# A change to a kernel

A Trainium2 kernel in Tile for eight cores. Each change is traced through the code before it is run; then its result is given, and at the end why.

## The inputs

From the reference program:

~~~python
D_MODEL = 1024
BATCH = 1
SEQ = 1024
DEPTH = 1
GRID_W = 64
CTX_LEN = 256
CHUNK = 64
EPS = 1e-6
NEG_BIG = -1e30
ML_HEADS = 4
ML_QK = D_MODEL // 8
ML_V = D_MODEL // 4
GLA_HEADS = 4
GLA_QK = D_MODEL // 8
GLA_V = D_MODEL // 4
GLA_RANK = 16
GLA_TAU = 16.0
CONV_K = 3
N_GROUPS = 4
EXPERTS_PER_GROUP = 4
N_EXPERTS = N_GROUPS * EXPERTS_PER_GROUP
TOP_K = 2
D_EXPERT = D_MODEL // 2
MOE_BLOCK = 128
ML_QK_W = ML_HEADS * ML_QK
ML_V_W = ML_HEADS * ML_V
GLA_QK_W = GLA_HEADS * GLA_QK
GLA_V_W = GLA_HEADS * GLA_V
IN_SIZES = (ML_QK_W, ML_QK_W, ML_V_W, ML_V_W, 4 * ML_HEADS,
            GLA_QK_W, GLA_QK_W, GLA_V_W, GLA_V_W, 2 * GLA_RANK,
            D_MODEL, D_MODEL)
IN_WIDTH = sum(IN_SIZES)
kernel_name = 'hybrid_mlstm_gla_hmoe_dit'
_drawn_inputs = setup_float32
def setup_float32(seed: int = 0) -> dict:
    key = jax.random.key(0)
    ks = jax.random.split(key, 26)
    def nrm(k, shape, scale):
        return jax.random.normal(k, shape, jnp.float32) * scale
    L = DEPTH
    d = D_MODEL
    inv = d ** -0.5
    gate_offset = jnp.array([0.0, 3.0], jnp.float32)[None, None, :, None]
    return {
        'x': nrm(ks[0], (BATCH, SEQ, d), 1.0),
        'c': nrm(ks[1], (BATCH, d), 1.0),
        'ctx': nrm(ks[2], (BATCH, CTX_LEN, d), 1.0),
        'c_ctx': nrm(ks[3], (d,), 1.0),
        'w_mod': nrm(ks[4], (L, d, 6 * d), 0.5 * inv),
        'b_mod': nrm(ks[5], (L, 6 * d), 0.01),
        'g_norm1': 1.0 + nrm(ks[6], (L, d), 0.1),
        'w_in': nrm(ks[7], (L, d, IN_WIDTH), inv),
        'ml_conv': nrm(ks[8], (L, CONV_K, CONV_K, 2 * ML_QK_W), 1.0 / CONV_K),
        'ml_conv_b': nrm(ks[9], (L, 2 * ML_QK_W), 0.01),
        'b_mgate': (nrm(ks[10], (L, 2, 2, ML_HEADS), 0.1) + gate_offset).reshape(L, 4 * ML_HEADS),
        'ml_norm': 1.0 + nrm(ks[11], (L, ML_V_W), 0.1),
        'gla_w2': nrm(ks[12], (L, 2, GLA_RANK, GLA_QK_W), GLA_RANK ** -0.5),
        'gla_b2': nrm(ks[13], (L, 2, GLA_QK_W), 0.01),
        'gla_norm': 1.0 + nrm(ks[14], (L, GLA_V_W), 0.1),
        'w_proj_m': nrm(ks[15], (L, ML_V_W, d), ML_V_W ** -0.5),
        'w_proj_g': nrm(ks[16], (L, GLA_V_W, d), GLA_V_W ** -0.5),
        'w_out': nrm(ks[17], (L, d, d), inv),
        'g_norm2': 1.0 + nrm(ks[18], (L, d), 0.1),
        'w_grp': nrm(ks[19], (L, d, N_GROUPS), inv),
        'b_grp': nrm(ks[20], (L, N_GROUPS), 0.01),
        'w_rexp': nrm(ks[21], (L, d, N_EXPERTS), inv),
        'b_rexp': nrm(ks[22], (L, N_EXPERTS), 0.01),
        'w_up': nrm(ks[23], (L, N_EXPERTS, d, 2 * D_EXPERT), inv),
        'w_down': nrm(ks[24], (L, N_EXPERTS, D_EXPERT, d), D_EXPERT ** -0.5),
        'g_final': 1.0 + nrm(ks[25], (d,), 0.1),
    }
def setup_float32(seed=0):
    import zlib
    import numpy as np
    out = dict(_drawn_inputs(seed))
    spreads = {}
    factors = {'ctx': 4.483,
     'c_ctx': 6.714,
     'b_mod': 4.567,
     'ml_conv_b': 23.532,
     'ml_norm': 4.913,
     'gla_w2': 2.827,
     'gla_b2': 27.295,
     'gla_norm': 4.153,
     'b_grp': 36.402,
     'b_rexp': 33.886}
    for name, (base, spread) in spreads.items():
        noise = np.random.default_rng([zlib.crc32(name.encode()), seed]).standard_normal(out[name].shape)
        drawn = base * np.exp(spread * noise) if base else spread * noise
        out[name] = __import__('jax').numpy.asarray(drawn.astype(out[name].dtype))
    for name, factor in factors.items():
        out[name] = (out[name] * factor).astype(out[name].dtype)
    return out
def setup_inputs():
    return {k: jnp.asarray(v).astype(jnp.bfloat16) for k, v in setup_float32(0).items()}
~~~

## The kernel

This version passes the check below. Parts that the changes do not touch are left out, as marked.

~~~python
import math
import concourse.bass as bass
from concourse import mybir
from concourse.kernels.custom_comms.mesh import tile_mesh_allgather_device
from concourse.kernels.custom_comms.operand import DstId, remote_transfer
from concourse.libnrt import PhysicalAddress, get_dma_mask_from_physical, logical_to_physical_core_id
F32 = mybir.dt.float32
BF = mybir.dt.bfloat16
ACT = mybir.ActivationFunctionType
ALU = mybir.AluOpType
AX = mybir.AxisListType
ds = bass.ds
GROUPS = [list(range(8))]
EPS = 1e-6
QSCALE = 128.0 ** -0.5
NEG = -1e30
def rank_address(arm, r):
    base = arm.logical - arm.logical % 8
    return PhysicalAddress.from_phys(logical_to_physical_core_id(base + r, arm.node_id_4), arm.node_id_4)
def engine_split(arm):
    legal = [get_dma_mask_from_physical(arm.pa.phys, rank_address(arm, r).phys) for r in range(8)]
    free, out = 0xFFFF, [0] * 8
    for r in sorted(range(8), key=lambda r: bin(legal[r]).count("1")):
        engines = [b for b in range(16) if (legal[r] & free) >> b & 1][:2]
        assert len(engines) == 2, legal
        out[r] = sum(1 << b for b in engines)
        free &= ~out[r]
    return out
def input_shard_spec():
    return {}
def kernel(tc, ins, outs):
    nc = tc.nc
    V, S, G, T, Y = nc.vector, nc.scalar, nc.gpsimd, nc.tensor, nc.sync
# ... lines 34 to 37 left out
    hf = pid % 2
    def dbg(name, ap):
        hook = globals().get("DBG")
        if hook is not None:
            hook(nc, name, ap)
    def bc(ap, n):
        return ap.unsqueeze(ap.ndim if hasattr(ap, "ndim") else len(ap.shape)).to_broadcast(list(ap.shape) + [n])
    from contextlib import ExitStack
    with ExitStack() as es:
# ... lines 47 to 53 left out
        def pa(shape, dt=F32):
            return psA.tile(shape, dt, name="pa")
        def pb(shape, dt=F32):
            return psB.tile(shape, dt, name="pb")
        def pc(shape, dt=F32):
            return psC.tile(shape, dt, name="pc")
        early = es1.enter_context(tc.sbuf_pool(name="early", bufs=1))
        xo = big.tile([128, 1024], BF, name="xo")
        Y.dma_start(out=xo[:], in_=ins["x"][0][ds(pid * 128, 128), :])
        rows = cst.tile([60, 128], BF, name="rows")
        Y.dma_start(out=rows[0:8, :], in_=ins["c"][0, :].rearrange("(k p) -> k p", p=128))
        Y.dma_start(out=rows[8:16, :], in_=ins["c_ctx"][:].rearrange("(k p) -> k p", p=128))
        wmod = early.tile([128, 8, 256], BF, name="wmod")
        wm_src = ins["w_mod"][0].rearrange("(k p) n -> p k n", p=128)
        Y.dma_start(out=wmod[:], in_=wm_src[:, :, ds(pid * 256, 256)])
        xc = early.tile([32, 1024], BF, name="xc")
        S.dma_start(out=xc[:], in_=ins["ctx"][0][ds(pid * 32, 32), :])
# ... lines 71 to 73 left out
        S.dma_start(out=rows[16:24, :], in_=ins["g_norm1"][0, :].rearrange("(k p) -> k p", p=128))
        cb = ins["ml_conv_b"][0, :].rearrange("(j n) -> j n", j=2)
        cw = ins["ml_conv"][0].rearrange("a b n -> (a b) n")
        G.dma_start(out=rows[30:32, :], in_=cb[:, ds(hd * 128, 128)])
        G.dma_start(out=rows[32:41, :], in_=cw[:, ds(hd * 128, 128)])
        G.dma_start(out=rows[41:50, :], in_=cw[:, ds(hd * 128 + 512, 128)])
        G.dma_start(out=rows[52:60, :], in_=ins["g_norm2"][0, :].rearrange("(k p) -> k p", p=128))
        G.dma_start(out=rows[50:52, :], in_=ins["gla_b2"][0][:, ds(hd * 128, 128)])
        W = hw.tile([128, 8, 1312], BF, name="W")
# ... lines 83 to 87 left out
        bg = big.tile([128, 1], BF, name="bg")
# ... lines 89 to 91 left out
        wx = big.tile([128, 8, 97], BF, name="wx")
        V.memset(wx[:], 0.0)
        qkp = big.tile([128, 2, 18 * 66 + 258], BF, name="qkp")
        V.memset(qkp[:], 0.0)
        def load_W2():
            Y.dma_start(out=W[:, :, 256:512], in_=win[:, :, ds(base + hd * 256 + 1024, 256)])
            Y.dma_start(out=W[:, :, 512:768], in_=win[:, :, ds(base + hd * 256 + 2048, 256)])
        wr = cst.tile([128, 8, 20], BF, name="wr")
        br = cst.tile([128, 20], BF, name="br")
        g2b = cst.tile([128, 1024], BF, name="g2b")
        gfb = cst.tile([128, 1024], BF, name="gfb")
        wpm = big.tile([128, 8, 1024], BF, name="wpm")
        up_src = ins["w_up"][0].rearrange("(g j) (k p) (s f c) -> g j p k s f c", j=4, p=128, s=2, f=2)
        dn_src = ins["w_down"][0].rearrange("(g j) (f k p) n -> g j f p k n", j=4, f=2, p=128)
        hdram = nc.dram_tensor("hdram", [1024, 1024], BF)
        ydram = nc.dram_tensor("ydram", [1024, 1024], BF)
        zrow = cst.tile([128, 256], BF, name="zrow")
        V.memset(zrow[:], 0.0)
        def late_loads():
            S.copy(out=wpm[0:1, 0, 0:1], in_=vsb[0:1, 4, 0:1])
            Y.dma_start(out=wpm[:], in_=ins["w_proj_m"][0].rearrange("(k p) n -> p k n", p=128))
            Y.dma_start(out=wr[:, :, 0:4], in_=ins["w_grp"][0].rearrange("(k p) n -> p k n", p=128))
            Y.dma_start(out=wr[:, :, 4:20], in_=ins["w_rexp"][0].rearrange("(k p) n -> p k n", p=128))
            Y.dma_start(out=br[:, 0:4], in_=ins["b_grp"][0:1, :].to_broadcast([128, 4]))
            Y.dma_start(out=br[:, 4:20], in_=ins["b_rexp"][0:1, :].to_broadcast([128, 16]))
            Y.dma_start(out=g2b[:], in_=ins["g_norm2"][0:1, :].to_broadcast([128, 1024]))
            Y.dma_start(out=gfb[:], in_=ins["g_final"][:].unsqueeze(0).to_broadcast([128, 1024]))
            Y.dma_start(out=ydram[:, :].rearrange("(p c) (a d) -> p (c a) d", p=128, d=256), in_=zrow[:].unsqueeze(1).to_broadcast([128, 32, 256]))
        onesf = cst.tile([128, 128], F32, name="onesf")
        G.memset(onesf[:], 1.0)
        idf = cst.tile([128, 128], F32, name="idf")
        G.affine_select(out=idf[:], in_=onesf[:], pattern=[[1, 128]], compare_op=ALU.is_equal, fill=0.0, base=0, channel_multiplier=-1)
        idb = cst.tile([128, 128], BF, name="idb")
        V.tensor_copy(out=idb[:], in_=idf[:])
        mhalf = cst.tile([128, 16], F32, name="mhalf")
        G.memset(mhalf[:], -0.5)
        oneb = cst.tile([128, 128], BF, name="oneb")
        G.memset(oneb[:], 1.0)
        utri = cst.tile([128, 128], BF, name="utri")
        G.affine_select(out=utri[:], in_=oneb[:], pattern=[[1, 128]], compare_op=ALU.is_gt, fill=0.0, base=0, channel_multiplier=-1)
        ios = cst.tile([128, 128], BF, name="ios")
        G.iota(ios[:], pattern=[[1, 128]], base=0, channel_multiplier=0, allow_small_or_imprecise_dtypes=True)
        iob = cst.tile([128, 16], F32, name="iob")
        G.iota(iob[:], pattern=[[1, 16]], base=0, channel_multiplier=0, allow_small_or_imprecise_dtypes=True)
        iop = cst.tile([128, 1], F32, name="iop")
        G.iota(iop[:], pattern=[[0, 1]], base=0, channel_multiplier=1, allow_small_or_imprecise_dtypes=True)
        thr = cst.tile([128, 8], F32, name="thr")
        G.iota(thr[:], pattern=[[128, 8]], base=0, channel_multiplier=0, allow_small_or_imprecise_dtypes=True)
        desc4 = cst.tile([128, 16], F32, name="desc4")
        G.iota(desc4[:], pattern=[[-1, 16]], base=16, channel_multiplier=0, allow_small_or_imprecise_dtypes=True)
        iob128 = cst.tile([128, 16], F32, name="iob128")
        G.iota(iob128[:], pattern=[[128, 16]], base=8192, channel_multiplier=0, allow_small_or_imprecise_dtypes=True)
        cum = cst.tile([128, 33], F32, name="cum")
# ... lines 145 to 147 left out
        cols = cst.tile([128, 64], F32, name="cols")
        V.tensor_copy(out=cols[:, 0:60], in_=pcols[:, 0:60])
        cth = cst.tile([128, 16], F32, name="cth")
        S.activation(out=cth[:], in_=cols[:, 0:16], func=ACT.Tanh, scale=0.5)
        V.scalar_tensor_tensor(out=cth[:], in0=cth[:], scalar=1.0, in1=cols[:, 0:16], op0=ALU.add, op1=ALU.mult)
        cs = cst.tile([128, 2, 8], BF, name="cs")
        V.tensor_scalar(out=cs[:].rearrange("p a b -> p (a b)"), in0=cth[:], scalar1=0.5, scalar2=None, op0=ALU.mult)
        ss = cst.tile([128, 2], F32, name="ss")
        rs = cst.tile([128, 2], F32, name="rs")
        xn = early.tile([128, 1024], BF, name="xn")
        cn = early.tile([32, 1024], BF, name="cn")
        hsend = early.tile([128, 8, 160], BF, name="hsend")
        V.scalar_tensor_tensor(out=xn[:], in0=xo[:], scalar=1.0, in1=xo[:], op0=ALU.mult, op1=ALU.mult, accum_out=ss[:, 0:1])
        V.scalar_tensor_tensor(out=cn[:], in0=xc[:], scalar=1.0, in1=xc[:], op0=ALU.mult, op1=ALU.mult, accum_out=ss[0:32, 1:2])
# ... lines 162 to 168 left out
        V.tensor_copy(out=hsend[:, :, 0:128], in_=pt[:])
# ... lines 170 to 172 left out
        V.tensor_copy(out=hsend[:, :, 128:160], in_=pt[:])
        hT0 = early.tile([128, 8, 8, 160], BF, name="hT0")
        tile_mesh_allgather_device(tc, hT0[:].rearrange("p r k t -> p r (k t)"), hsend[:].rearrange("p k t -> p (k t)"), "R p f -> S p R f", replica_groups=GROUPS, stream="h")
        def mod_part(wm, nv):
            pm = pb([128, 2, 2])
            for b in range(2):
                for k in range(8):
                    T.matmul(pm[:, b, 0:nv], lhsT=wm[:, k, b * 128:(b + 1) * 128], rhs=cs[:, 0:nv, k], start=(k == 0), stop=(k == 7))
            return pm
        mine1 = cst.tile([128, 2, 2], F32, name="mine1")
        ev1 = cst.tile([128, 8, 4], F32, name="ev1")
        pm = mod_part(wmod, 2)
        V.tensor_tensor(out=mine1[:], in0=pm[:], in1=bc(cols[:, 24:26], 2), op=ALU.add)
        tile_mesh_allgather_device(tc, ev1[:], mine1[:].rearrange("p a b -> p (a b)"), "R p f -> S p R f", replica_groups=GROUPS, stream="m")
        sh1 = cst.tile([128, 2, 8], F32, name="sh1")
        A1 = cst.tile([128, 2, 8], F32, name="A1")
# ... lines 189 to 192 left out
        hT = hw.tile([128, 8, 1280], BF, name="hT")
# ... lines 194 to 199 left out
        V.tensor_copy(out=W[0:1, 0, 256:257], in_=hT0[0:1, 0, 0, 0:1])
        load_W2()
        mine2 = cst.tile([128, 2, 2], F32, name="mine2")
        ev2 = cst.tile([128, 8, 4], F32, name="ev2")
        SEG = [(0, 256), (256, 512), (768, 512)]
        vsb = big.tile([128, 10, 260], BF, name="vsb")
        G.memset(vsb[:, :, 256:260], 1.0)
        gate = big.tile([128, 8, 256], BF, name="gate")
        pay = big.tile([128, 8, 256], BF, name="pay")
        paym = big.tile([128, 8, 512], BF, name="paym")
        rcv = big.tile([128, 8, 256], BF, name="rcv")
        rcvm = big.tile([128, 4, 512], BF, name="rcvm")
        hss = cst.tile([128, 2, 8], F32, name="hss")
# ... lines 213 to 215 left out
        def mod2():
            for p in range(2):
                pm = mod_part(wmod2[:, p, :, :], 1)
                V.tensor_tensor(out=mine2[:, p, :], in0=pm[:, :, 0], in1=cols[:, 26 + 2 * p:28 + 2 * p], op=ALU.add)
        es1.close()
        def proj_T(lhs, si):
            s0, sn = SEG[si]
            pt = pa([128, 512])
            for k in range(8):
                l = lhs(k)
                T.matmul(pt[0:l.shape[-1], 0:sn], lhsT=l, rhs=hT[:, k, s0:s0 + sn], start=(k == 0), stop=(k == 7))
            return pt
        def proj_vo(c):
            pt = pa([128, 512])
            n = 256 if c < 2 else 512
            for k in range(8):
                T.matmul(pt[:, 0:n], lhsT=hT[:, k, c * 128:(c + 1) * 128], rhs=W[:, k, 256:256 + n], start=(k == 0), stop=(k == 7))
            S.copy(out=vsb[:, c, 0:256], in_=pt[:, 0:256])
            return pt
        def proj_mg(c):
            pt = pa([128, 512])
            for k in range(8):
                T.matmul(pt[:], lhsT=hT[:, k, (c + 2) * 128:(c + 3) * 128], rhs=W[:, k, 800:1312], start=(k == 0), stop=(k == 7))
            S.activation(out=paym[:, c, :], in_=pt[:], func=ACT.Tanh, scale=0.5)
        wout = hT[:].rearrange("p k t -> p (k t)")[:, 0:8192].rearrange("p (k n) -> p k n", n=1024)
        wpg = W[:].rearrange("p k t -> p (k t)")[:, 0:8192].rearrange("p (k n) -> p k n", n=1024)
        def load_proj():
            Y.dma_start(out=wpg, in_=ins["w_proj_g"][0].rearrange("(k p) n -> p k n", p=128))
            Y.dma_start(out=wout, in_=ins["w_out"][0].rearrange("(k p) n -> p k n", p=128))
        def fin_sq(c, h, aw):
            jk = aw.tile([128, 256], BF, name="jk2", bufs=1)
            S.activation(out=jk[:], in_=h, func=ACT.Square, accum_out=hss[:, 0, c:c + 1])
        def fin_rs(c):
            V.tensor_scalar(out=hss[:, 1, c:c + 1], in0=hss[:, 0, c:c + 1], scalar1=1.0 / 256, scalar2=EPS, op0=ALU.mult, op1=ALU.add)
            G.tensor_tensor(out=hss[:, 1, c:c + 1], in0=hss[:, 1, c:c + 1], in1=mhalf[:, 0:1], op=ALU.pow)
        def fin_gate(c, h, aw):
            y = aw.tile([128, 256], BF, name="yrow")
            V.scalar_tensor_tensor(out=y[:], in0=h, scalar=hss[:, 1, c:c + 1], in1=gate[:, c, :], op0=ALU.mult, op1=ALU.mult)
            return y
        def fin_send(c, y):
            pt = pb([128, 2, 128], BF)
            for b in range(2):
                T.transpose(pt[:, b, :], y[:, b * 128:(b + 1) * 128], idb[:])
            S.copy(out=pay[:, c, :].rearrange("p (b t) -> p b t", t=128), in_=pt[:])
        READY = {5: (3, 4), 6: (2, 5), 7: (1, 6), 8: (0, 7)}
        class OutPipe:
            def __init__(self, aw):
                self.aw, self.q, self.t = aw, [], 0
            def step(self, c=None, h=None):
                t, q = self.t, self.q
                if c is not None:
# ... lines 267 to 276 left out
            def flush(self):
                for _ in range(3):
                    self.step()
        def mlstm():
            ar = tc.sbuf_pool(name="arm", bufs=1)
            aw = tc.sbuf_pool(name="armw", bufs=3)
            with ar as ar, aw as aw:
                nrm = ar.tile([128, 256], BF, name="nrm")
# ... lines 285 to 287 left out
                nrh = ar.tile([128, 256], BF, name="nrh")
# ... lines 289 to 291 left out
                dgs = ar.tile([128, 18, 128], BF, name="dgs")
                for i in range(18):
                    V.tensor_scalar(out=dgs[:, i, :], in0=idb[:], scalar1=cols[:, 32 + i:33 + i], scalar2=None, op0=ALU.mult)
                gi = ar.tile([33, 1280], F32, name="gi")
                lf = ar.tile([33, 1280], F32, name="lf")
                af = ar.tile([33, 1280], F32, name="af")
                Fc = ar.tile([33, 1280], F32, name="Fc")
                M = ar.tile([33, 1280], F32, name="M")
                R = ar.tile([97, 1280], F32, name="R")
                for t_ in (gi, lf, af, R):
                    G.memset(t_[:], 0.0)
                def scan_pos(s0, sn):
                    return (256 - s0 - sn) if s0 < 256 else (256 + 1280 - s0 - sn)
                def bview(row, s0, sn):
                    p0 = scan_pos(s0, sn)
                    return row[32:33, p0:p0 + sn][:, ::-1]
# ... lines 308 to 343 left out
                qk = ar.tile([128, 2, 1280], BF, name="qk")
# ... lines 345 to 359 left out
                colt = {nm: ar.tile([128, 2, 10], F32, name="col" + nm) for nm in ("g", "wu", "enm")}
# ... lines 361 to 373 left out
                lnq = ar.tile([128, 1], F32, name="lnq")
                G.memset(lnq[:], math.log(QSCALE))
                ends = ar.tile([128, 2, 10], F32, name="ends")
                prev = ar.tile([128, 2, 10], F32, name="prev")
                dec = ar.tile([128, 2, 10], F32, name="dec")
                D = ar.tile([128, 2, 8, 128], BF, name="D")
                wq = ar.tile([128, 2, 8, 128], BF, name="wq")
                for d in range(2):
# ... lines 382 to 397 left out
                    for hf in range(2):
                        ps3 = pts[1 + hf][:].rearrange("p (c t) -> p c t", t=128)
                        aD = aw.tile([128, 4, 128], F32, name="aD")
# ... lines 401 to 404 left out
                        aW = aw.tile([128, 4, 128], F32, name="aW")
# ... lines 406 to 409 left out
                kw = ar.tile([128, 2, 10, 128], BF, name="kw")
# ... lines 411 to 419 left out
                P = dgs[:].rearrange("p a b -> p (a b)")[:, 0:2048].rearrange("p (d c t) -> p d c t", d=2, c=8)
# ... lines 421 to 428 left out
                def vo(c):
                    pt = proj_vo(c)
                    if c >= 2:
                        tg = aw.tile([128, 256], BF, name="tg")
                        S.activation(out=tg[:], in_=pt[:, 256:512], func=ACT.Tanh, scale=0.5)
                        V.scalar_tensor_tensor(out=gate[:, c - 2, :], in0=tg[:], scalar=1.0, in1=nrh[:], op0=ALU.add, op1=ALU.mult)
                Cb = ar.tile([128, 2, 8, 257], BF, name="Cb")
                orders = [list(range(10)), [1, 0] + list(range(9, 1, -1))]
                Cs = ar.tile([128, 2, 257], F32, name="Cs")
# ... lines 438 to 440 left out
                rd = ar.tile([128, 2, 8], F32, name="rd")
                def dens(cs):
                    den = pb([128, 2, 8])
                    for c in cs:
                        for d in range(2):
                            T.matmul(den[:, d, c:c + 1], lhsT=P[:, d, c, :], rhs=vsb[:, 2 + c, 256:257], start=True, stop=False)
                            T.matmul(den[:, d, c:c + 1], lhsT=qw[:, d, c, :], rhs=Cb[:, d, c, 256:257], start=False, stop=True)
                    sl = slice(cs[0], cs[1] + 1, cs[1] - cs[0])
                    V.scalar_tensor_tensor(out=rd[:, :, sl], in0=den[:, :, sl], scalar=-1.0, in1=colt["enm"][:, :, 2 + cs[0]:3 + cs[1]:cs[1] - cs[0]], op0=ALU.mult, op1=ALU.max)
                    V.tensor_tensor(out=rd[:, :, sl], in0=rd[:, :, sl], in1=den[:, :, sl], op=ALU.max)
                    V.reciprocal(out=rd[:, :, sl], in_=rd[:, :, sl])
                def stage_h(c):
                    hs = aw.tile([128, 256], F32, name="hs", bufs=4)
                    nm = pa([128, 2, 256])
                    for d in range(2):
                        T.matmul(nm[:, d, :], lhsT=P[:, d, c, :], rhs=vsb[:, 2 + c, 0:256], start=True, stop=False)
                        T.matmul(nm[:, d, :], lhsT=qw[:, d, c, :], rhs=Cb[:, d, c, 0:256], start=False, stop=True)
                    S.activation(out=hs[:], in_=nm[:, 0, :], func=ACT.Copy, scale=rd[:, 0, c:c + 1])
                    V.scalar_tensor_tensor(out=hs[:], in0=nm[:, 1, :], scalar=rd[:, 1, c:c + 1], in1=hs[:], op0=ALU.mult, op1=ALU.add)
                    return hs[:]
# ... lines 461 to 485 left out
        def gla():
            ar = tc.sbuf_pool(name="garm", bufs=1)
            aw = tc.sbuf_pool(name="garmw", bufs=3)
            with ar as ar, aw as aw:
                nrm = ar.tile([128, 256], BF, name="gnrm")
                Y.dma_start(out=nrm[:], in_=ins["gla_norm"][0:1, ds(hd * 256, 256)].to_broadcast([128, 256]))
                w2p = ar.tile([32, 2, 128], BF, name="w2p")
# ... lines 493 to 496 left out
                lrT = ar.tile([32, 1280], BF, name="lrT")
# ... lines 498 to 500 left out
                nrh = ar.tile([128, 256], BF, name="nrh")
                V.tensor_scalar(out=nrh[:], in0=nrm[:], scalar1=0.5, scalar2=None, op0=ALU.mult)
                ob = ar.tile([128, 128], BF, name="ob")
                G.memset(ob[:], 1.0)
                bdm = ar.tile([128, 4, 32], BF, name="bdm")
                G.affine_select(out=bdm[:], in_=ob[:].rearrange("p (a b) -> p a b", b=32), pattern=[[-32, 4], [0, 32]], compare_op=ALU.is_ge, fill=0.0, base=0, channel_multiplier=1)
                G.affine_select(out=bdm[:], in_=bdm[:], pattern=[[32, 4], [0, 32]], compare_op=ALU.is_ge, fill=0.0, base=31, channel_multiplier=-1)
                msk = ar.tile([128, 2, 128], BF, name="msk")
# ... lines 509 to 511 left out
                rmask = ar.tile([128, 2, 4, 128], BF, name="rmask")
# ... lines 513 to 515 left out
                qt = ar.tile([128, 2, 8, 128], BF, name="qt")
                qh = ar.tile([128, 2, 8, 128], BF, name="qh")
                kh = ar.tile([128, 2, 8, 128], BF, name="kh")
                qo = ar.tile([128, 2, 8, 128], BF, name="qo")
                kk = ar.tile([128, 2, 3, 8, 128], BF, name="kk")
                G.memset(kk[:], 0.0)
                G.memset(qo[:], 0.0)
                kn = ar.tile([128, 2, 10, 128], BF, name="kn")
                dec = ar.tile([128, 2, 10], F32, name="gdec")
                b = ar.tile([128, 1280], F32, name="gb")
# ... lines 526 to 530 left out
                for d in range(2):
                    mn = aw.tile([128, 1280], F32, name="mn", tag="f", bufs=4)
                    ab = aw.tile([128, 1280], F32, name="ab", tag="f", bufs=4)
# ... lines 534 to 541 left out
                onec = ar.tile([128, 1], F32, name="onec")
# ... lines 543 to 551 left out
                for c in range(10):
# ... lines 553 to 557 left out
                    if c >= 2:
                        tg = aw.tile([128, 256], BF, name="gtg")
# ... lines 560 to 562 left out
                for d in range(2):
# ... lines 564 to 576 left out
                    E = aw.tile([128, 8, 128], BF, name="E", tag="h", bufs=3)
                    S.activation(out=E[:], in_=bx, func=ACT.Exp, scale=I16)
                    V.tensor_tensor(out=qt[:, d, :, :], in0=qs, in1=E[:], op=ALU.mult)
                    t1 = aw.tile([128, 10, 128], F32, name="t1", tag="f", bufs=4)
                    V.tensor_tensor(out=t1[:], in0=b3[:, :, e:e + 1].to_broadcast([128, 10, 128]), in1=b3, op=ALU.subtract)
                    Ek = aw.tile([128, 10, 128], BF, name="Ek", tag="h", bufs=3)
# ... lines 583 to 591 left out
                    t2 = aw.tile([128, 8, 128], F32, name="t2", tag="f", bufs=4)
# ... lines 593 to 595 left out
                    E1 = aw.tile([128, 8, 128], BF, name="E1", tag="h", bufs=3)
                    S.activation(out=E1[:], in_=t2[:], func=ACT.Exp, scale=I16)
                    V.tensor_tensor(out=qh[:, d, :, :], in0=qs, in1=E1[:], op=ALU.mult)
                    E2 = aw.tile([128, 8, 128], BF, name="E2", tag="h", bufs=3)
                    S.activation(out=E2[:], in_=t2[:], func=ACT.Exp, scale=-I16)
                    V.tensor_tensor(out=kh[:, d, :, :], in0=ks[:, 2:10, :], in1=E2[:], op=ALU.mult)
                    for n in range(3):
# ... lines 603 to 607 left out
                        tq = aw.tile([128, 8, 32], F32, name="tq", tag="f", bufs=4)
                        G.tensor_tensor(out=tq[:], in0=bx[:, :, 32 * ts:32 * ts + 32], in1=ref.to_broadcast([128, 8, 32]), op=ALU.subtract)
                        Eq = aw.tile([128, 8, 32], BF, name="Eq", tag="h", bufs=3)
# ... lines 611 to 613 left out
                        tk = aw.tile([128, 8, 96], F32, name="tk", tag="f", bufs=4)
                        G.tensor_tensor(out=tk[:, :, 0:w], in0=ref.to_broadcast([128, 8, w]), in1=bx[:, :, k0:k1], op=ALU.subtract)
                        Ekk = aw.tile([128, 8, 96], BF, name="Ekk", tag="h", bufs=3)
# ... lines 617 to 621 left out
                Pall = ar.tile([128, 8, 128], BF, name="gP")
                def scores(c):
# ... lines 624 to 636 left out
                    pm_ = aw.tile([128, 2, 128], F32, name="pm_")
# ... lines 638 to 640 left out
                def stage_h(c):
                    nm = pa([128, 256])
                    T.matmul(nm[:], lhsT=Pall[:, c, :], rhs=vsb[:, 2 + c, 0:256], start=True, stop=False)
                    T.matmul(nm[:], lhsT=qt[:, 0, c, :], rhs=Cb[:, 0, c, :], start=False, stop=False)
                    T.matmul(nm[:], lhsT=qt[:, 1, c, :], rhs=Cb[:, 1, c, :], start=False, stop=True)
                    return nm[:]
                Cb = ar.tile([128, 2, 8, 256], BF, name="gCb")
                orders = [list(range(10)), [1, 0] + list(range(9, 1, -1))]
                Cs = ar.tile([128, 2, 256], F32, name="gCs")
# ... lines 650 to 668 left out
        ccm = tc.collective(replica_groups=GROUPS, shared_outs=[rcv[:], rcvm[:], ev2[:]], sems=3)
# ... lines 670 to 674 left out
        post = es.enter_context(tc.sbuf_pool(name="post", bufs=1))
# ... lines 676 to 679 left out
        for arm in tc.SwitchCoreId([mybir.EngineType.Pool]):
            me = arm.logical % 8
            if me >= 4:
                dsts = [rank_address(arm, r) for r in range(8)]
                cca.remote_dma_fused([remote_transfer(dst_ids=[DstId(rid=dst.rid, pnc=dst.pnc)], dma_engine_mask=engine_split(arm)[r],
                                                      remote_sem=cca.sems[2].sem, src=paym[:, r, :], dst=rcvm[:, me - 4, :]) for r, dst in enumerate(dsts)])
            cca.wait_inc(cca.sems[2], 4 * 2, acquire=[rcvm[:]])
        cca.wait_inc(cca.sems[0], inc, acquire=[rcv[:]])
        cca.wait_inc(cca.sems[1], inc2, acquire=[ev2[:]])
        ccm.__exit__(None, None, None)
        wup = post.tile([128, 4, 8, 512], BF, name="wup")
        V.tensor_copy(out=wup[0:1, :, 0, :].rearrange("p g (s c) -> p g s c", s=2)[:, :, :, 0], in_=rcvm[0:1, 0, 0:8].rearrange("p (g s) -> p g s", s=2))
        wdn = post.tile([128, 4, 2, 1024], BF, name="wdn")
        V.tensor_copy(out=wdn[0:1, :, 0, 0], in_=rcvm[0:1, 0, 0:4])
# ... lines 694 to 696 left out
        for g_ in range(4):
            Y.dma_start(out=wdn[:, g_, :, :], in_=dn_src[g_, ds(jx, 1), ds(hf, 1), :, :, :].squeeze(1).squeeze(0))
        def keep_warm(n, after):
            pw = pc([128, 512])
            for _ in range(n):
                T.matmul(pw[:], lhsT=after, rhs=wpm[:, 0, 0:512], start=True, stop=True)
        HALF = [slice(n * 512, (n + 1) * 512) for n in range(2)]
        def transpose_half(src, dst, n):
            pt = pb([128, 4, 128], BF)
            for i in range(4):
                T.transpose(pt[:, i, :], src[:, (4 * n + i) * 128:(4 * n + i + 1) * 128], idb[:])
            (S.copy if n else V.tensor_copy)(out=dst[:, 4 * n:4 * n + 4, :], in_=pt[:])
        ev2b = cst.tile([128, 8, 4], BF, name="ev2b")
        V.tensor_copy(out=ev2b[:], in_=ev2[:])
# ... lines 711 to 714 left out
        def row_bcast(p, r0, half):
            pt = pa([128, 512])
            for kk in range(4):
                k = half * 4 + kk
                col = ev2b[:, r0 + k // 2, p * 2 + k % 2:p * 2 + k % 2 + 1]
                T.matmul(pt[:, kk * 128:(kk + 1) * 128], lhsT=col.to_broadcast([128, 128]), rhs=idb[:], start=True, stop=True)
            return pt
        A2c = cst.tile([128, 4, 2], F32, name="A2c")
        V.scalar_tensor_tensor(out=A2c[:], in0=ev2[:, 0:4, 2:4], scalar=1.0, in1=cols[:, 52:60].rearrange("p (r b) -> p r b", b=2), op0=ALU.add, op1=ALU.mult)
        wrA = post.tile([128, 8, 20], BF, name="wrA")
        V.tensor_tensor(out=wrA[:], in0=wr[:], in1=bc(A2c[:].rearrange("p r b -> p (r b)"), 20), op=ALU.mult)
        ym = post.tile([128, 1024], BF, name="ym", tag="ym")
        ymT = post.tile([128, 8, 128], BF, name="ymT", tag="ymT")
        for n, o in enumerate(HALF):
# ... lines 729 to 731 left out
            t1 = wk.tile([128, 512], F32, name="yt1")
# ... lines 733 to 738 left out
            t2 = wk.tile([128, 512], F32, name="yt2")
# ... lines 740 to 746 left out
        def w_out(n, k0):
            for k in range(k0, k0 + 4):
                T.matmul(pws[n][:], lhsT=ymT[:, k, :], rhs=wout[:, k, HALF[n]], start=(k == 0), stop=(k == 7))
# ... lines 750 to 754 left out
        wall = post.tile([128, 8, 16], BF, name="wall")
        ccm = tc.collective(replica_groups=GROUPS, shared_outs=[wall[:], hdram[:, :]], sems=3)
        cc = ccm.__enter__()
        x2 = post.tile([128, 1024], F32, name="x2")
        x2b = post.tile([128, 1024], BF, name="x2b", tag="ym")
        xa = post.tile([128, 1024], F32, name="xa")
        st2 = cst.tile([128, 4], F32, name="st2")
        x2T = post.tile([128, 8, 128], BF, name="x2T", tag="hx")
        for n, o in enumerate(HALF):
            V.tensor_tensor(out=x2[:, o], in0=pws[n][:], in1=gt1h[:, o], op=ALU.mult)
            V.tensor_tensor(out=x2[:, o], in0=x2[:, o], in1=xo[:, o], op=ALU.add)
            jk = wk.tile([128, 512], BF, name="jk3")
# ... lines 767 to 771 left out
        lgb = cst.tile([128, 20], F32, name="lgb")
        V.tensor_tensor(out=lgb[:], in0=plb[:], in1=br[:], op=ALU.add)
# ... lines 774 to 779 left out
        V.tensor_tensor(out=st2[:, 2:3], in0=st2[:, 0:1], in1=st2[:, 1:2], op=ALU.add)
        V.tensor_scalar(out=st2[:, 2:3], in0=st2[:, 2:3], scalar1=1.0 / 1024, scalar2=EPS, op0=ALU.mult, op1=ALU.add)
        G.tensor_tensor(out=st2[:, 3:4], in0=st2[:, 2:3], in1=mhalf[:, 0:1], op=ALU.pow)
        h2 = post.tile([128, 1024], BF, name="h2", tag="h2")
        h2inc = []
        def send_h2(n):
            h2inc.append(cc.remote_dma_broadcast_einops(hdram[:, HALF[n]], h2[:, HALF[n]], remote_sem=cc.sems[1 + n], repeat="R p f -> S (R p) f"))
# ... lines 787 to 792 left out
        lg = cst.tile([128, 20], F32, name="lg")
        V.scalar_tensor_tensor(out=lg[:], in0=plg[:], scalar=st2[:, 3:4], in1=lgb[:], op0=ALU.mult, op1=ALU.add)
        for half in range(2):
            S.copy(out=gt2b[:, HALF[half]], in_=row_bcast(1, 4, half)[:])
        wts16 = post.tile([128, 16], BF, name="wts16")
        rt = cst.tile([128, 160], F32, name="rt")
        gm, gs, eg = rt[:, 0:1], rt[:, 1:2], rt[:, 4:8]
        V.tensor_reduce(out=gm, in_=lg[:, 0:4], axis=AX.X, op=ALU.max)
        V.tensor_scalar(out=eg, in0=lg[:, 0:4], scalar1=gm, scalar2=None, op0=ALU.subtract)
        ohg = rt[:, 8:12]
        V.scalar_tensor_tensor(out=ohg, in0=lg[:, 0:4], scalar=gm, in1=desc4[:, 0:4], op0=ALU.is_equal, op1=ALU.mult)
        S.activation(out=eg, in_=eg, func=ACT.Exp, accum_out=gs)
        V.tensor_reduce(out=rt[:, 2:3], in_=ohg, axis=AX.X, op=ALU.max)
        off = rt[:, 12:16]
        V.tensor_scalar(out=off, in0=ohg, scalar1=rt[:, 2:3], scalar2=NEG, op0=ALU.not_equal, op1=ALU.mult)
        le = rt[:, 16:32]
        V.tensor_tensor(out=le.rearrange("p (g e) -> p g e", e=4), in0=lg[:, 4:20].rearrange("p (g e) -> p g e", e=4), in1=bc(off, 4), op=ALU.add)
        m1, m2 = rt[:, 32:33], rt[:, 33:34]
        def first_max(src, mx, oh, tmp1):
            V.tensor_reduce(out=mx, in_=src, axis=AX.X, op=ALU.max)
            V.scalar_tensor_tensor(out=oh, in0=src, scalar=mx, in1=desc4[:], op0=ALU.is_equal, op1=ALU.mult)
            V.tensor_reduce(out=tmp1, in_=oh, axis=AX.X, op=ALU.max)
            V.tensor_scalar(out=oh, in0=oh, scalar1=tmp1, scalar2=None, op0=ALU.is_equal)
        oh1, oh2, le2 = rt[:, 48:64], rt[:, 64:80], rt[:, 80:96]
        first_max(le, m1, oh1, rt[:, 34:35])
        V.scalar_tensor_tensor(out=le2, in0=oh1, scalar=-2e30, in1=le, op0=ALU.mult, op1=ALU.add)
        V.tensor_reduce(out=m2, in_=le2, axis=AX.X, op=ALU.max)
        V.tensor_tensor(out=rt[:, 36:37], in0=m2, in1=m1, op=ALU.subtract)
        S.activation(out=rt[:, 37:38], in_=rt[:, 36:37], func=ACT.Exp)
        V.scalar_tensor_tensor(out=oh2, in0=le2, scalar=m2, in1=desc4[:], op0=ALU.is_equal, op1=ALU.mult)
        V.tensor_reduce(out=rt[:, 35:36], in_=oh2, axis=AX.X, op=ALU.max)
        V.scalar_tensor_tensor(out=rt[:, 38:39], in0=rt[:, 37:38], scalar=1.0, in1=gs, op0=ALU.add, op1=ALU.mult)
        V.reciprocal(out=rt[:, 39:40], in_=rt[:, 38:39])
        wts = rt[:, 96:112]
        V.tensor_scalar(out=oh2, in0=oh2, scalar1=rt[:, 35:36], scalar2=rt[:, 37:38], op0=ALU.is_equal, op1=ALU.mult)
        V.tensor_tensor(out=wts, in0=oh1, in1=oh2, op=ALU.add)
        V.tensor_scalar(out=wts16[:], in0=wts, scalar1=rt[:, 39:40], scalar2=None, op0=ALU.mult)
        n1 = cc.remote_dma_broadcast_einops(wall[:], wts16[:], remote_sem=cc.sems[0], repeat="R p f -> S p R f")
        send_h2(1)
        cc.wait_inc(cc.sems[0], n1, acquire=[wall[:]])
        for n in range(2):
            cc.wait_inc(cc.sems[1 + n], h2inc[n], acquire=[hdram[:, HALF[n]]])
        ccm.__exit__(None, None, None)
        NB = 11
        I32 = mybir.dt.int32
        wsel = wall[:].rearrange("p r (g j) -> p r g j", j=4)[:, :, :, ds(jx, 1)].squeeze(3)
        mkb = post.tile([128, 4, 8], BF, name="mkb")
        V.tensor_scalar(out=mkb[:].rearrange("p g c -> p c g"), in0=wsel, scalar1=0.0, scalar2=None, op0=ALU.is_gt)
        prk = pb([128, 36])
        rank, tot = prk[:, 0:32].rearrange("p (g c) -> p g c", c=8), prk[:, 32:36]
        T.matmul(prk[:, 0:32], lhsT=utri[:], rhs=mkb[:].rearrange("p g c -> p (g c)"), start=True, stop=False)
        for d in range(1, 8):
            T.matmul(rank[:, :, d:8], lhsT=oneb[:], rhs=mkb[:, :, 0:8 - d], start=False, stop=(d == 7))
        ptot = pb([128, 4])
        for c in range(8):
            T.matmul(ptot[:], lhsT=oneb[:], rhs=mkb[:, :, c], start=(c == 0), stop=(c == 7))
        wsum = post.tile([128, 8], F32, name="wsum")
        V.tensor_reduce(out=wsum[:], in_=wsel, axis=AX.X, op=ALU.add)
        pre = post.tile([128, 4, 8], F32, name="pre")
        V.scalar_tensor_tensor(out=pre[:], in0=mkb[:], scalar=8192.0, in1=rank, op0=ALU.mult, op1=ALU.add)
        pos = post.tile([128, 5, 8], F32, name="pos")
        pre1, slot, qst, bst, blk = (pos[:, i, :] for i in range(5))
        pri = post.tile([128, 8], I32, name="pri")
        V.tensor_reduce(out=pri[:], in_=pre[:].rearrange("p g c -> p c g"), axis=AX.X, op=ALU.max)
        nbt = post.tile([128, 4, 8], F32, name="nbt")
        V.tensor_copy(out=pre1, in_=pri[:])
        V.tensor_tensor(out=nbt[:], in0=bc(ptot[:], 8), in1=thr[:].unsqueeze(1).to_broadcast([128, 4, 8]), op=ALU.is_gt)
        slo = post.tile([128, 8], I32, name="slo")
        V.tensor_single_scalar(out=slo[:], in_=pri[:], scalar=127, op=ALU.bitwise_and)
        V.tensor_copy(out=slot, in_=slo[:])
        V.tensor_tensor_scan(cum[:, 1:33], onesf[:, 0:32], nbt[:].rearrange("p g k -> p (g k)"), 0.0, ALU.mult, ALU.add)
        ohs = post.tile([128, 8, 128], BF, name="ohs")
        def slot_oh(c):
            (G if c >= 6 else V).tensor_scalar(out=ohs[:, c, :], in0=ios[:], scalar1=slot[:, c:c + 1], scalar2=None, op0=ALU.is_equal)
        for c in (6, 7, 0, 1):
            slot_oh(c)
        stm = post.tile([128, 4, 8], F32, name="stm")
        V.tensor_tensor(out=stm[:], in0=mkb[:], in1=bc(cum[:, 0:32:8], 8), op=ALU.mult)
        V.tensor_tensor(out=qst, in0=pre1, in1=slot, op=ALU.subtract)
        V.tensor_reduce(out=bst, in_=stm[:].rearrange("p g c -> p c g"), axis=AX.X, op=ALU.add)
        for c in (2, 3):
            slot_oh(c)
        V.scalar_tensor_tensor(out=blk, in0=bst, scalar=128.0, in1=qst, op0=ALU.mult, op1=ALU.add)
        ohb = post.tile([128, 8, 4, NB], BF, name="ohb")
        slot_oh(4)
        V.tensor_tensor(out=ohb[:, :, 3, :], in0=iob128[:, 0:NB].unsqueeze(1).to_broadcast([128, 8, NB]), in1=bc(blk, NB), op=ALU.is_equal)
        S.activation(out=ohb[:, :, 0, :], in_=ohb[:, :, 3, :], func=ACT.Copy, scale=iop[:])
        slot_oh(5)
        V.tensor_tensor(out=ohb[:, :, 1, :], in0=ohb[:, :, 3, :], in1=bc(iob[:, 0:8], NB), op=ALU.mult)
        V.tensor_tensor(out=ohb[:, :, 2, :], in0=ohb[:, :, 3, :], in1=bc(wsum[:], NB), op=ALU.mult)
        plist = pb([128, 4, NB])
        for c in range(8):
            T.matmul(plist[:].rearrange("p a b -> p (a b)"), lhsT=ohs[:, c, :], rhs=ohb[:, c, :, :].rearrange("p a b -> p (a b)"), start=(c == 0), stop=(c == 7))
        idx0 = post.tile([128, NB], I32, name="idx0")
        idx1 = post.tile([128, NB], I32, name="idx1")
        lst = post.tile([128, 2, NB], F32, name="lst")
        warm = post.tile([1, 1], F32, name="warm")
        S.activation(out=warm[:], in_=ohb[0:1, 0, 0, 0:1], func=ACT.Silu)
        V.tensor_copy(out=lst[:, 0, :], in_=plist[:, 0, :])
        V.scalar_tensor_tensor(out=idx0[:], in0=plist[:, 1, :], scalar=128.0, in1=lst[:, 0, :], op0=ALU.mult, op1=ALU.add)
        keep_warm(7, ohb[:].rearrange("p c a b -> p (c a b)")[:, 0:128])
        V.scalar_tensor_tensor(out=lst[:, 1, :], in0=plist[:, 1, :], scalar=128.0, in1=lst[:, 0, :], op0=ALU.mult, op1=ALU.add)
        V.tensor_scalar(out=lst[:, 0, :], in0=plist[:, 3, :], scalar1=-4096.0, scalar2=4096.0, op0=ALU.mult, op1=ALU.add)
        V.tensor_tensor(out=idx1[:], in0=lst[:, 0, :], in1=lst[:, 1, :], op=ALU.add)
        idxh = post.tile([128, 2], I32, name="idxh")
        for n in range(2):
            V.tensor_scalar(out=idxh[:, n:n + 1], in0=idx1[:, 6:7], scalar1=2, scalar2=n, op0=ALU.mult, op1=ALU.add)
        wgt = post.tile([128, NB], F32, name="wgt")
        V.tensor_copy(out=wgt[:], in_=plist[:, 2, :])
        gbf = post.tile([1, NB, 4], F32, name="gbf")
        V.tensor_tensor(out=gbf[:], in0=cum[0:1, 8:33:8].unsqueeze(1).to_broadcast([1, NB, 4]), in1=bc(iob[0:1, 0:NB], 4), op=ALU.is_le)
        gbr = post.tile([1, 16], F32, name="gbr")
        V.tensor_reduce(out=gbr[:, 0:NB], in_=gbf[:], axis=AX.X, op=ALU.add)
        V.tensor_scalar(out=gbr[:, 0:NB], in0=gbr[:, 0:NB], scalar1=3.0, scalar2=None, op0=ALU.min)
        V.tensor_copy(out=gbr[:, NB:NB + 1], in_=cum[0:1, 32:33])
        gbi = post.tile([1, 16], I32, name="gbi")
        V.tensor_copy(out=gbi[:, 0:NB + 1], in_=gbr[:, 0:NB + 1])
        NSTAT = 7
        wupf = wup[:].rearrange("p g k n -> p (g k n)")
        wdnf = wdn[:].rearrange("p g k n -> p (g k n)")
        yin = wout
        oall = wpm
        def gather(b_, xg):
            G.indirect_dma_start(out=xg, out_offset=None, in_=hdram[:, :], in_offset=bass.IndirectOffsetOnAxis(ap=idx0[:, b_:b_ + 1], axis=0))
        def blk_in(xg):
            xgT = wk.tile([128, 8, 128], BF, name="xgT")
            pt = pb([128, 8, 128], BF)
            for k in range(8):
                T.transpose(pt[:, k, :], xg[:, k * 128:(k + 1) * 128], idb[:])
            V.tensor_copy(out=xgT[:, 0:4, :], in_=pt[:, 0:4, :])
            S.copy(out=xgT[:, 4:8, :], in_=pt[:, 4:8, :])
            return xgT
        def blk_up(b_, xgT):
            gv = T.value_load(gbi[0:1, b_:b_ + 1], min_val=0, max_val=3)
            pu = pa([128, 512])
            for k in range(8):
                T.matmul(pu[:], lhsT=xgT[:, k, :], rhs=wupf[:, ds(gv * 4096 + k * 512, 512)], start=(k == 0), stop=(k == 7))
            sg = wk.tile([128, 256], F32, name="sg")
            S.activation(out=sg[:], in_=pu[:, 0:256], func=ACT.Silu)
            ac = wk.tile([128, 256], BF, name="ac")
            V.scalar_tensor_tensor(out=ac[:], in0=sg[:], scalar=wgt[:, b_:b_ + 1], in1=pu[:, 256:512], op0=ALU.mult, op1=ALU.mult)
            return ac, gv
        def blk_act(ac):
            pt2 = pb([128, 2, 128], BF)
            for f in range(2):
                T.transpose(pt2[:, f, :], ac[:, f * 128:(f + 1) * 128], idb[:])
            acT = wk.tile([128, 2, 128], BF, name="acT")
            V.tensor_copy(out=acT[:], in_=pt2[:])
            return acT
        def blk_down(acT, gv):
            pys = []
            for n in range(2):
                py = pc([128, 512])
                for f in range(2):
                    T.matmul(py[:], lhsT=acT[:, f, :], rhs=wdnf[:, ds(gv * 2048 + f * 1024 + n * 512, 512)], start=(f == 0), stop=(f == 1))
                pys.append(py)
            return pys
        scat = []
        def scatter(b_, yb, n=None):
            if n is None:
                i = G.indirect_dma_start(out=ydram[:, :], out_offset=bass.IndirectOffsetOnAxis(ap=idx1[:, b_:b_ + 1], axis=0), in_=yb[:], in_offset=None,
                                         bounds_check=1023, oob_is_err=False)
            else:
                i = G.indirect_dma_start(out=ydram[:, :].rearrange("t (n f) -> (t n) f", n=2), out_offset=bass.IndirectOffsetOnAxis(ap=idxh[:, n:n + 1], axis=0),
                                         in_=yb[:, HALF[n]], in_offset=None, bounds_check=2047, oob_is_err=False)
            for p in scat:
                tc.declare_no_dep(i.ins, p.ins, reason="the scattered rows are distinct")
            scat.append(i)
        def blk_out(b_, pys, split):
            yb = wk.tile([128, 1024], BF, name="yb")
            for n in range(2):
                V.tensor_tensor(out=yb[:, n * 512:(n + 1) * 512], in0=pys[n][:], in1=gt2b[:, n * 512:(n + 1) * 512], op=ALU.mult)
                if split:
                    scatter(b_, yb, n)
            if not split:
                scatter(b_, yb)
            return yb
        def blocks(bs, xg, last):
            xgT = blk_in(xg[0])
            prev = None
            for i, b_ in enumerate(bs):
                ac, gv = blk_up(b_, xgT)
                if i + 1 < len(bs):
                    xgT = blk_in(xg[i + 1])
                if prev is not None:
                    pys = blk_down(*prev[1:])
                acT = blk_act(ac)
                if prev is not None:
                    blk_out(prev[0], pys, False)
                prev = (b_, acT, gv)
            return blk_out(prev[0], blk_down(*prev[1:]), last)
        xgs = [wpg[:, b_, :] for b_ in range(NSTAT)]
        for b_ in range(NSTAT):
            gather(b_, xgs[b_])
        nblk = nc.values_load(gbi[0:1, NB:NB + 1], min_val=0, max_val=NB)
        with tc.If(nblk > NSTAT):
            rest = range(NSTAT, NB)
            xgr = [wpm[:, i, :] for i in range(NB - NSTAT)]
            for b_ in rest:
                gather(b_, xgr[b_ - NSTAT])
            blocks(rest, xgr, False)
        scat = []
        ccm = tc.collective(replica_groups=GROUPS, shared_outs=[yin, oall[:]], sems=4)
        cc = ccm.__enter__()
        yb = blocks(range(NSTAT), xgs, True)
        pys = []
        for o in HALF:
            py = pa([128, 512])
            T.matmul(py[:], lhsT=idf[:], rhs=x2[:, o], start=True, stop=False)
            pys.append(py)
        keep_warm(20, yb[:, 896:1024])
        ns = []
        for n in range(2):
            i = cc.remote_dma_broadcast_einops(yin[:, :, n * 512:(n + 1) * 512], ydram[:, n * 512:(n + 1) * 512], remote_sem=cc.sems[n], rearrange="R (S p) f -> S p R f")
            ns.append(i)
        for n in range(2):
            cc.wait_inc(cc.sems[n], ns[n], acquire=[yin[:, :, n * 512:(n + 1) * 512]])
        xg3 = post.tile([128, 1024], F32, name="xg3")
        for n, o in enumerate(HALF):
            for r in range(8):
                T.matmul(pys[n][:], lhsT=idb[:], rhs=yin[:, r, o], start=False, stop=(r == 7))
            jk = wk.tile([128, 512], BF, name="jk3")
            S.activation(out=jk[:], in_=pys[n][:], func=ACT.Square, accum_out=st2[:, n:n + 1])
            V.tensor_tensor(out=xg3[:, o], in0=pys[n][:], in1=gfb[:, o], op=ALU.mult)
            if n == 0:
                V.tensor_scalar(out=st2[:, 2:3], in0=st2[:, 0:1], scalar1=1.0 / 1024, scalar2=EPS, op0=ALU.mult, op1=ALU.add)
        V.scalar_tensor_tensor(out=st2[:, 2:3], in0=st2[:, 1:2], scalar=1.0 / 1024, in1=st2[:, 2:3], op0=ALU.mult, op1=ALU.add)
        G.tensor_tensor(out=st2[:, 3:4], in0=st2[:, 2:3], in1=mhalf[:, 0:1], op=ALU.pow)
        of = post.tile([128, 1024], BF, name="of", tag="h2")
        V.tensor_scalar(out=of[:, HALF[0]], in0=xg3[:, HALF[0]], scalar1=st2[:, 3:4], scalar2=None, op0=ALU.mult)
        S.activation(out=of[:, HALF[1]], in_=xg3[:, HALF[1]], func=ACT.Copy, scale=st2[:, 3:4])
        for arm in tc.SwitchCoreId([mybir.EngineType.Pool]):
            me = arm.logical % 8
            dst = rank_address(arm, 0)
            masks = [get_dma_mask_from_physical(rank_address(arm, r).phys, dst.phys) for r in range(8)]
            for n, o in enumerate(HALF):
                if me:
                    cc.remote_dma(oall[:, me, o], of[:, o], remote_sem=cc.sems[2 + n], pid=dst.pnc, routing_id=dst.rid, dma_engine_mask=masks[me])
                else:
                    cc.wait_inc(cc.sems[2 + n], sum(bin(m).count("1") for m in masks[1:]), acquire=[oall[:, 1:8, o]])
        ccm.__exit__(None, None, None)
        osrc = outs[0][0].rearrange("(c p) d -> p c d", p=128)
        S.dma_start(out=osrc[:, 0, :], in_=of[:])
        for n, o in enumerate(HALF):
            for c in range(1, 8, 2):
                c1 = min(c + 2, 8)
                (Y if c % 4 == 1 else S).dma_start(out=osrc[:, c:c1, o], in_=oall[:, c:c1, o])
~~~

## The check

Each version is built for the chip and then run in the instruction-level simulator with its race detector on. The run must end, and the outputs must be finite and agree with the reference within bounds. A version can fail by a data race, a semaphore race, a deadlock, NaN or inf, wrong values, a read of memory that it has not written, or a refusal by the build. The simulator fills memory that was never written with NaN and refuses most reads of bytes that still belong to an earlier tile. Tile gives a tile its slot at its first write; tiles of one tag take their slots in the order in which the code first writes them, while other ready work may be reordered; a deadlock over slots is found when the kernel is built.

## Change 1, to the kernel above

~~~diff
--- before.py
+++ after.py
@@ -894,9 +894,6 @@
         V.scalar_tensor_tensor(out=lst[:, 1, :], in0=plist[:, 1, :], scalar=128.0, in1=lst[:, 0, :], op0=ALU.mult, op1=ALU.add)
         V.tensor_scalar(out=lst[:, 0, :], in0=plist[:, 3, :], scalar1=-4096.0, scalar2=4096.0, op0=ALU.mult, op1=ALU.add)
         V.tensor_tensor(out=idx1[:], in0=lst[:, 0, :], in1=lst[:, 1, :], op=ALU.add)
-        idxh = post.tile([128, 2], I32, name="idxh")
-        for n in range(2):
-            V.tensor_scalar(out=idxh[:, n:n + 1], in0=idx1[:, 6:7], scalar1=2, scalar2=n, op0=ALU.mult, op1=ALU.add)
         wgt = post.tile([128, NB], F32, name="wgt")
         V.tensor_copy(out=wgt[:], in_=plist[:, 2, :])
         gbf = post.tile([1, NB, 4], F32, name="gbf")
@@ -948,26 +945,19 @@
                 pys.append(py)
             return pys
         scat = []
-        def scatter(b_, yb, n=None):
-            if n is None:
-                i = G.indirect_dma_start(out=ydram[:, :], out_offset=bass.IndirectOffsetOnAxis(ap=idx1[:, b_:b_ + 1], axis=0), in_=yb[:], in_offset=None,
-                                         bounds_check=1023, oob_is_err=False)
-            else:
-                i = G.indirect_dma_start(out=ydram[:, :].rearrange("t (n f) -> (t n) f", n=2), out_offset=bass.IndirectOffsetOnAxis(ap=idxh[:, n:n + 1], axis=0),
-                                         in_=yb[:, HALF[n]], in_offset=None, bounds_check=2047, oob_is_err=False)
+        def scatter(b_, yb):
+            i = G.indirect_dma_start(out=ydram[:, :], out_offset=bass.IndirectOffsetOnAxis(ap=idx1[:, b_:b_ + 1], axis=0), in_=yb[:], in_offset=None,
+                                     bounds_check=1023, oob_is_err=False)
             for p in scat:
                 tc.declare_no_dep(i.ins, p.ins, reason="the scattered rows are distinct")
             scat.append(i)
-        def blk_out(b_, pys, split):
+        def blk_out(b_, pys):
             yb = wk.tile([128, 1024], BF, name="yb")
             for n in range(2):
                 V.tensor_tensor(out=yb[:, n * 512:(n + 1) * 512], in0=pys[n][:], in1=gt2b[:, n * 512:(n + 1) * 512], op=ALU.mult)
-                if split:
-                    scatter(b_, yb, n)
-            if not split:
-                scatter(b_, yb)
+            scatter(b_, yb)
             return yb
-        def blocks(bs, xg, last):
+        def blocks(bs, xg):
             xgT = blk_in(xg[0])
             prev = None
             for i, b_ in enumerate(bs):
@@ -978,29 +968,30 @@
                     pys = blk_down(*prev[1:])
                 acT = blk_act(ac)
                 if prev is not None:
-                    blk_out(prev[0], pys, False)
+                    blk_out(prev[0], pys)
                 prev = (b_, acT, gv)
-            return blk_out(prev[0], blk_down(*prev[1:]), last)
+            return blk_out(prev[0], blk_down(*prev[1:]))
         xgs = [wpg[:, b_, :] for b_ in range(NSTAT)]
         for b_ in range(NSTAT):
             gather(b_, xgs[b_])
+        ccm = tc.collective(replica_groups=GROUPS, shared_outs=[yin, oall[:]], sems=4)
+        cc = ccm.__enter__()
+        yb = blocks(range(NSTAT), xgs)
+        late = post.tile([128, 128], BF, name="late")
+        S.copy(out=late[:], in_=yb[:, 896:1024])
         nblk = nc.values_load(gbi[0:1, NB:NB + 1], min_val=0, max_val=NB)
         with tc.If(nblk > NSTAT):
             rest = range(NSTAT, NB)
-            xgr = [wpm[:, i, :] for i in range(NB - NSTAT)]
             for b_ in rest:
-                gather(b_, xgr[b_ - NSTAT])
-            blocks(rest, xgr, False)
-        scat = []
-        ccm = tc.collective(replica_groups=GROUPS, shared_outs=[yin, oall[:]], sems=4)
-        cc = ccm.__enter__()
-        yb = blocks(range(NSTAT), xgs, True)
+                gather(b_, xgs[b_ - NSTAT])
+            scat = []
+            blocks(rest, xgs)
         pys = []
         for o in HALF:
             py = pa([128, 512])
             T.matmul(py[:], lhsT=idf[:], rhs=x2[:, o], start=True, stop=False)
             pys.append(py)
-        keep_warm(20, yb[:, 896:1024])
+        keep_warm(20, late[:])
         ns = []
         for n in range(2):
             i = cc.remote_dma_broadcast_einops(yin[:, :, n * 512:(n + 1) * 512], ydram[:, n * 512:(n + 1) * 512], remote_sem=cc.sems[n], rearrange="R (S p) f -> S p R f")
~~~

### Trace

1. The hunks in order.
 - Hunk 1 removes `idxh` (I32, 8 bytes per partition) and its two V instructions.
 - Hunk 2 drops the half-row form of `scatter` and the `split` argument of `blk_out`; each block now sends one 1024-column row scatter.
 - `blocks` loses `last`.
 - Hunk 3 moves `tc.collective(... shared_outs=[yin, oall[:]], sems=4)` and the static blocks 0 to 6 ahead of `tc.If(nblk > NSTAT)`. It adds `late` ([128, 128] BF, 256 bytes, pool `post`). The four conditional gathers go to `xgs[0..3]` (views of `wpg`) instead of `wpm[:, 0..3, :]`. `scat = []` moves into the If, and `keep_warm(20, ...)` takes `late[:]`.

2. Removed names. `idxh` was read only in the removed branch of `scatter`. Its input `idx1` is still written by `V.tensor_tensor(out=idx1[:], ...)`. Both calls of `blocks` now pass two arguments, and both calls of `blk_out` inside it pass two. No printed call keeps the old signature. `HALF` is still defined for its other users.

3. Does the whole-row scatter of block 6 write the same bytes as the two halves? The old rows were `2*idx1 + n` of a view with 512 columns, that is, row `idx1`, columns n*512 to n*512+511. The new form writes row `idx1`, columns 0 to 1023. A padding slot has `plist[:, 3]` equal to 0, so `lst[:, 0]` becomes 4096, `idx1` is at least 4096, and `bounds_check=1023` with `oob_is_err=False` drops it. The old bound 2047 dropped 8192 likewise. The scatter reads all of `yb`, and both V multiplications wrote both halves earlier in the code, so Tile orders it after both.

4. Block loop, static. `blocks(range(7), xgs)`: trip i=0 has b_=0, computes `blk_up(0, ...)`, loads `xgs[1]`, makes `acT`, and stores prev. Trip i=3 runs down for block 2, then `blk_out(2, pys)`. Trip i=6 has no next input, finishes block 5, and the return finishes block 6 and gives its `yb`. All seven gathers were issued above.
 Conditional: `rest = range(7, 11)`. Gather 7 goes to `xgs[0]`, 10 to `xgs[3]`; `blocks(rest, xgs)` reads `xg[0]` for block 7 and `xg[i + 1]` up to `xg[3]`, because i=3 fails `i + 1 < len(bs)`. `wgt`, `idx0`, `idx1` and `gbi` are indexed by b_ = 7 to 10, inside NB = 11. Buffer and block match.

5. Reuse of `wpg[:, 0:4, :]`: can gather 7 overwrite a row that the transposes of block 0 still read? Those transposes read `xg[:, k * 128:(k + 1) * 128]` of the same tile `W`, through the same views, and are traced before the gather. Tile records the write-after-read, so the Pool DMA waits for the TensorE reads. The write after the earlier gather 0 is also covered: its data landed before the transposes could run. A DMA is not ordered by its queue, per the Trainium skill's DMA page, so this closure rests on the tracked dependency rather than on both gathers being issued by Pool.

6. `scat` and declared independence. `scat` is rebound at kernel-function level, and `scatter` looks it up in that scope at call time. For the static pass it starts at `[]`, and scatter 6 declares independence from scatters 0 to 5. Inside the If it is emptied before the first conditional scatter, so scatter 7 keeps its write-after-write edge on `ydram` to the static ones, and 8 to 10 are independent only of those within the block. Are rows inside a pass distinct? Each token has one selected slot per core: `pri` takes the maximum over the four groups. A token could have two groups only if routing picked two, but `off` masks all but one group. Distinct rows hold. Zeroing of `ydram` by `late_loads` stays before every scatter.

7. The remote send of `ydram`. It is traced after the If, so it depends on static scatters and on conditional ones. A core with nblk of 7 or less skips the four; Tile handles the joined paths as it did for the earlier arrangement, where static scatters had to follow the If. Here the reader follows it instead. No half-row scatter remains for the two column-half sends to pair with, so each simply waits for full rows.

8. The collective now open across the If. What may peers write after the ready signal? `yin` (= `wout`) and `oall` (= `wpm`). Inside the If, gathers touch `wpg`, a view of `W`; matmuls read `wupf` and `wdnf`; neither is shared. The old If wrote `wpm`; left there, that write would have fallen inside the open collective, but the new target avoids it. `keep_warm` still reads `wpm[:, 0, 0:512]`; remote writes go to `oall[:, me, o]` with `if me`, so index 0 is never written. `w_out` reads of `wout` precede the entry.

9. Can the data-dependent branch hang a peer? Branch outcomes differ between cores, since `wsel` uses `jx`. Nothing inside the If waits on a peer or increments a peer's semaphore: sends, `wait_inc` on `cc.sems[0..3]`, and exit are all outside it. A slow core only delays its sends. Increment counts `ns[n]` come from the unconditional calls. Control flow within an open collective already occurs with `tc.SwitchCoreId`, so the collective does not exclude branching as such; an If there is the less certain construct.

10. `late`. Written by `S.copy(out=late[:], in_=yb[:, 896:1024])`, columns produced by the n=1 multiplication, 128 of them, full partitions, bf16 in SBUF on ScalarE: legal. It comes before the conditional `yb` tiles, so the slot of block 6's `yb` is released after this copy and its scatter, with no later reader to hold it through the If. As lhsT it is [128, 128], with a bf16 rhs of 512 columns filling one PSUM bank. Growth is 256 bytes less 32, since the slot of `idxh` was padded to 32; the pool total cannot be formed.

11. PSUM and tile lifetimes over the If. The final `pys` accumulators get `start=True` after the If, so no group is open across it. Block tiles from `pa`, `pb`, `pc` and `wk` are consumed within their own pass. `x2`, `idf`, `gt2b` and `wgt` are written well before. `wpm` row 0 now always holds `w_proj_m`, written by `late_loads`, so `keep_warm` reads initialized data. Its result is discarded.

12. Weighing. No step left an unordered access, a stale index or an unmatched wait. The riskiest new access is the conditional gather into `xgs[0..3]`, closed by the tracked dependence on the static `T.transpose(pt[:, k, :], xg[...], idb[:])`. Residual doubt lies in how the builder treats an If inside an open collective, and in unseen pool totals. The forecast is a pass.

Verdict before the run: it passes the check (chance of passing: 83 in 100).

### Result

The version passed the check.

## Why change 1 passed

A near version deadlocked:

~~~text
concourse.bass_interp.DeadlockException: Deadlock detected!
Tile yb_3545 (needed by I-3436, BassTileConditionalBlock from kernel.py::981) is waiting for a slot of tag 'yb' (without tag= or offset=, a tile's tag is its name) of pool 'wk2' (bufs=2); only 1 of that tag's slots is held (by yb_3416), but this control-flow block can't start until as many are free as its body uses.
If the tiles on a line above must be live at the same time, raise bufs= for their tag or give some of them another tag.
Core 0, ins I-3654, InstMatmult from kernel.py::990 deadlocked waiting for instruction I-3612, InstMatmult from kernel.py::926 to start in instruction I-3654
[cut]
~~~

From that version to this one:

~~~diff
--- before.py
+++ after.py
@@ -978,4 +978,6 @@
         cc = ccm.__enter__()
         yb = blocks(range(NSTAT), xgs)
+        late = post.tile([128, 128], BF, name="late")
+        S.copy(out=late[:], in_=yb[:, 896:1024])
         nblk = nc.values_load(gbi[0:1, NB:NB + 1], min_val=0, max_val=NB)
         with tc.If(nblk > NSTAT):
@@ -990,5 +992,5 @@
             T.matmul(py[:], lhsT=idf[:], rhs=x2[:, o], start=True, stop=False)
             pys.append(py)
-        keep_warm(20, yb[:, 896:1024])
+        keep_warm(20, late[:])
         ns = []
         for n in range(2):
~~~

The weakest place was the pool slot of `yb`. `tc.If(nblk > NSTAT)` is scheduled as one unit, and its four conditional blocks allocate `yb` tiles. The near version's message says that tag 'yb' of pool 'wk2' has `bufs=2`, that one slot is held by yb_3416, and that "this control-flow block can't start until as many are free as its body uses". The body therefore needs both slots.

In the near version the static pass's last `yb` was still read after the block by `keep_warm(20, yb[:, 896:1024])`. Its slot could not be released until that read, and the read stands after the If: the block waits for the slot, and the slot waits for matmuls behind the block. The InstMatmult that the message names, from line 990, is not one of those reads: it is the `T.matmul(py[:], lhsT=idf[:], ...)` traced just before `keep_warm`, and it waits for a matmul of line 926, in the `blk_up` that the block's body calls, to start.

Here `S.copy(out=late[:], in_=yb[:, 896:1024])` moves the columns into `late`, a tile of `post`, before the If, and `keep_warm(20, late[:])` reads that. The last readers of `yb` are then the copy and its scatter, both before the block, so both slots come free. The rule comes from the message. In the older kernel the static blocks followed the If, so no static `yb` was live across it.

On a chip. No chip run of this version is shown, and a pass in the simulator leaves that open.

The trace in hindsight. The forecast was right. Step 10 decided it: the slot is released after the copy and scatter "with no later reader to hold it through the If". It did not state `bufs=2` or that the block needs every slot its body uses, which the printed lines omit. Step 12 nevertheless ranked the gather into `xgs[0..3]` as the riskiest access; the near run shows it was the `yb` slot.

Step 8's "the old If wrote `wpm`; left there, that write would have fallen inside the open collective" is sound. Step 7's "Tile handles the joined paths as it did" leans on the builder. The pass settles the doubt of steps 9 and 12 about an If inside an open collective for the build; whether any core took the branch in the run is not printed. The unseen pool totals also fitted.

To carry over. When a conditional block is moved after other work, check each pool tag its body uses for a tile written before the block and read after it. In the near version that one held slot of two stopped the block from starting.
